# A change to a kernel

A Trainium2 kernel in raw Bass. Each change is traced through the code before it is run; then its result is given, and at the end why.

## The inputs

From the reference program:

~~~python
D_MODEL = 1024
BATCH = 1
SEQ = 512
DEPTH = 1
GRID_W = 64
HEAD_DIM_A = 128
N_Q_HEADS_A = 8
N_KV_HEADS_A = 2
ROPE_THETA = 10000.0
Q_BLOCK = 128
HEAD_DIM_B = 64
N_HEADS_PER_DIL = 4
DIL_PAIRS = ((128, 1), (512, 4), (2048, 16))
N_HEADS_B = N_HEADS_PER_DIL * len(DIL_PAIRS)
BAND_BLOCK = 64
N_REL_BUCKETS = 32
REL_MAX_DIST = 1024
D_FF = 4 * D_MODEL
D_PLE = 256
NORM_EPS = 1e-6
NEG_INF = -1e30
SPLIT_SIZES = (
    N_Q_HEADS_A * HEAD_DIM_A,
    N_KV_HEADS_A * HEAD_DIM_A,
    N_KV_HEADS_A * HEAD_DIM_A,
    N_HEADS_B * HEAD_DIM_B,
    N_HEADS_B * HEAD_DIM_B,
    N_HEADS_B * HEAD_DIM_B,
    D_MODEL,
    D_MODEL,
)
D_IN_PROJ = sum(SPLIT_SIZES)
MEM_LEN = 256
RET_HEADS = 4
RET_HEAD_DIM = 128
RET_WIDTH = RET_HEADS * RET_HEAD_DIM
DIFF_HEADS = 4
DIFF_HALF_DIM = 64
DIFF_V_DIM = 2 * DIFF_HALF_DIM
DIFF_WIDTH = DIFF_HEADS * DIFF_V_DIM
MIX_WIDTH = RET_WIDTH + DIFF_WIDTH
IN_COLS = 4 * RET_WIDTH + 3 * DIFF_WIDTH
MEM_HEADS = 4
D_FF_2 = 2816
EPS = 1e-6
def setup_inputs(seed=0):
    out = dict(first_inputs(seed))
    for name, value in second_inputs(seed + 1).items():
        if name != "x":
            out[name + "_2"] = value
    return out
def setup_inputs(seed=0):
    import zlib
    import numpy as np
    out = dict(_drawn_inputs(seed))
    spreads = {}
    factors = {'norm_mix_g': 6.079,
     'b_gate': 8.0,
     'q_norm_g': 8.0,
     'k_norm_g': 8.0,
     'norm_ple_g': 7.14,
     'norm_ffn1_2': 5.686,
     'ret_norm_2': 8.0,
     'diff_q_norm_2': 8.0,
     'diff_k_norm_2': 8.0,
     'diff_norm_2': 8.0,
     'norm_mem_q_2': 8.0,
     'norm_mem_kv_2': 8.0,
     'mem_q_norm_2': 8.0,
     'mem_k_norm_2': 8.0,
     'norm_ffn2_2': 8.0,
     'norm_out_2': 2.88}
    for name, (base, spread) in spreads.items():
        noise = np.random.default_rng([zlib.crc32(name.encode()), seed]).standard_normal(out[name].shape)
        drawn = base * np.exp(spread * noise) if base else spread * noise
        out[name] = __import__('jax').numpy.asarray(drawn.astype(out[name].dtype))
    for name, factor in factors.items():
        out[name] = (out[name] * factor).astype(out[name].dtype)
    return out
~~~

## The kernel

This version passes the check below. Parts that the changes do not touch are left out, as marked.

~~~python
import math
from contextlib import ExitStack
import concourse.bass as bass
import concourse.mybir as mybir
import numpy as np
P = 128
SEQ = 512
D = 1024
KT = D // P
F32 = mybir.dt.float32
F32R = mybir.dt.float32r
ALU = mybir.AluOpType
# ... lines 13 to 49 left out
STAT = {s: i for i, s in enumerate(STATS)}
# ... lines 51 to 81 left out
def build(nc, wstream, xT, pT, memT, gains, mats, rope, hot, relb, perm, decay, alibi, out):
    with ExitStack() as ctx:
        def sem(name):
            return ctx.enter_context(nc.semaphore(name))
        def sb(stack, name, shape, dt=F32):
            return stack.enter_context(nc.sbuf_tensor(name, shape, dt))
        gain = sb(ctx, "gain", [P, N_GAINS])
        gain2 = sb(ctx, "gain2", [P, KT])
        nmax = sb(ctx, "nmax", [P, 8])
        mx = sb(ctx, "mx", [P, 8])
        lsum = sb(ctx, "lsum", [P, 8])
        rl = sb(ctx, "rl", [P, 8])
        lam_t = sb(ctx, "lam_t", [P, 8])
        relb_s = sb(ctx, "relb_s", [33, 12])
        mat_a = sb(ctx, "mat_a", [P, 2, P])
        sb(ctx, "to_line", [P, LINE_PAD])
        x = sb(ctx, "x", [P, KT, SEQ])
        h1_hi = sb(ctx, "h1_hi", [P, KT, SEQ], F32R)
        h1_lo = sb(ctx, "h1_lo", [P, KT, SEQ], F32R)
        w_raw = sb(ctx, "w_raw", [P, RAW, KT, P])
        w_hi = sb(ctx, "w_hi", [P, 2, KT, P], F32R)
# ... lines 103 to 111 stand in the diff
        h2_hi = sb(ctx, "h2_hi", [P, KT, SEQ], F32R)
        h2_lo = sb(ctx, "h2_lo", [P, KT, SEQ], F32R)
        with ExitStack() as first:
            ar = sb(first, "arena1", [P, 41 * SEQ])
        with ExitStack() as first:
            hid_hi = sb(first, "hid_hi", [P, 16, SEQ], F32R)
            hid_lo = sb(first, "hid_lo", [P, 16, SEQ], F32R)
            pw = sb(first, "pw", [P, 4, SEQ], F32R)
        with ExitStack() as first:
# ... lines 121 to 128 stand in the diff
        def blk(t, i):
            return t[:, i * SEQ:(i + 1) * SEQ]
        def z_a(i):
            return blk(ar, i)
        va_tok = ar[:, 12 * SEQ:14 * SEQ].rearrange("p (t c) -> p t c", t=QT)
# ... lines 134 to 140 left out
        ob_T = ar[:, 38 * SEQ:40 * SEQ].rearrange("p (b t) -> p b t", b=2)
# ... lines 142 to 159 left out
        def a2(i):
            return ar2[:, i, :]
        rq0, rk0, rv0, dq0, dk0, dv0, dt0 = 0, 4, 8, 12, 16, 20, 24
# ... lines 163 to 175 left out
        st = ctx.enter_context(nc.psum_tensor("st", [P, SEQ], F32))
# ... lines 177 to 191 left out
        gain_in, mat_in, hot_in, relb_in = sem("gain_in"), sem("mat_in"), sem("hot_in"), sem("relb_in")
# ... lines 193 to 196 left out
        def s(name):
            if name not in S:
                S[name] = sem(name)
            return S[name]
# ... lines 201 to 211 left out
        def unit(pe, u, slot, dst, xh, xl, n_k=KT, start=True, stop=True, ready=None, k0=0, k1=KT, used=1, end=None):
            for half in range(2):
# ... lines 214 to 217 left out
                for k in ks:
                    if ready is not None and ready[1] + k > 0:
                        pe.wait_ge(ready[0], ready[1] + k)
                    first, last = start and k == 0, stop and k == n_k - 1
# ... lines 222 to 256 left out
        def stat_pe(pe, name, parts, waits, lhs=None, width=SEQ, to=st, free=True):
            q = STAT[name]
            if free:
                pe.wait_ge(stat_rstd if q and held(q - 1) else stat_v, q)
            for semaphore, value in waits:
                pe.wait_ge(semaphore, value)
            for j, part in enumerate(parts):
                m = nc.tensor.matmul(to[:, 0:width], ones if lhs is None else lhs, part,
                                     start=j == 0, stop=j == len(parts) - 1)
            m.then_inc(stat_sum, 1)
        def stat_act(act, name, dst, n, width=SEQ, total=None, eps="eps", ready=None):
# ... lines 268 to 277 left out
            nc.scalar.activation(vb[:, 0:width], dst, ACT.Square).then_inc(stat_sq, 1)
            act.wait_ge(stat_sq, q + 1)
            nc.scalar.activation(dst, dst, ACT.Identity, scale=-0.5 / n).then_inc(stat_half, 1)
        def stat_v_dve(dve, name, n, width=SEQ, total=None, eps=EPS):
            total = st if total is None else total
            dve.wait_ge(stat_sq, STAT[name] + 1)
            to = total if held(STAT[name]) else vb
            nc.vector.scalar_tensor_tensor(to[:, 0:width], total[:, 0:width], n * eps, vb[:, 0:width], ALU.add, ALU.mult).then_inc(stat_v, 1)
# ... lines 286 to 297 left out
        def split_act(act, tag, n, b, hi, gname, src_wait):
# ... lines 299 to 304 left out
            nc.scalar.activation(tp[b], x[:, n, :], ACT.Square).then_inc(h_sq, 1)
        def split_dve(dve, tag, n, b, hi, lo, gname):
            if hi is not None:
                dve.wait_ge(h_hi, n + (blocks0(tag) + 1))
                nc.vector.scalar_tensor_tensor(lo[:, n, :], x[:, n, :], gain[:, GAINS[gname] + n:GAINS[gname] + n + 1] if isinstance(n, int) else gain[:, bass.ds(n + GAINS[gname], 1)],
                                               hi[:, n, :].bitcast(F32), ALU.mult, ALU.subtract).then_inc(h_lo, 1)
            dve.wait_ge(h_sq, n + (blocks0(tag) + 1))
            dve.wait_ge(h_sum, n + (sums0(tag) + 1))
            nc.vector.tensor_tensor(ssum[:], tp[b], ssum[:], ALU.add).then_inc(h_sum, 1)
# ... lines 314 to 318 left out
        def residual_dve(dve, stage, coef, per_out, hi, lo, gname, pairs=KT // 2):
            nc.vector.memset(ssum[:], 0.0).then_inc(h_sum, 1)
# ... lines 321 to 360 left out
        def b_v_copy_act(act, k):
# ... lines 362 to 364 left out
            to = v_off[:, :, c * P:(c + 1) * P] if off else vb_tok[:, c // 2, :, (c % 2) * P:(c % 2 + 1) * P]
# ... lines 366 to 401 left out
        def b_add_dve(dve, c, of):
            to = ob_T[:, c, :].rearrange("p (j r) -> p r j", r=4)
# ... lines 404 to 499 left out
        def b_other_dve(dve, c):
# ... lines 501 to 515 left out
            nc.vector.tensor_tensor(w(1), w(0), tc[:, 0], ALU.subtract).then_inc(s("b_mix"), 1)
            nc.vector.tensor_tensor(w(2), w(0), oc[:, 0], ALU.subtract).then_inc(s("b_mix"), 1)
# ... lines 518 to 583 left out
        def rope_sq_act(act, j):
# ... lines 585 to 587 left out
            nc.scalar.activation(sq[:, j % 2, :], z_a(item(j)), ACT.Square).then_inc(s("a_sq"), 1)
# ... lines 589 to 592 left out
        def rope_rotate_sp(sp, j):
            sp.wait_ge(acc_read, G0["a_proj"] + item(j) + 1)
            sp.wait_ge(s("a_rot_used"), counted(j - 1))
            for q in range(4):
                sp.dma_start(rot[j % 2][32 * q:32 * q + 32, :], z_a(item(j))[32 * (q ^ 1):32 * (q ^ 1) + 32, :]).then_inc(s(f"a_rot{j % 2}"), 16)
        def rope_turn_dve(dve, j):
# ... lines 599 to 601 left out
            nc.vector.scalar_tensor_tensor(tmp[:, 0, :], z_a(item(j)), g_col(g), cos_t, ALU.mult, ALU.mult).then_inc(s("a_t1"), 1)
            dve.wait_ge(s(f"a_rot{j % 2}"), 64 * (j // 2 + 1))
            nc.vector.scalar_tensor_tensor(tmp[:, 1, :], rot[j % 2], g_col(gr), sin_t, ALU.mult, ALU.mult).then_inc(s("a_rot_used"), 1)
            dve.wait_ge(s("a_t1"), j + 1)
            dve.wait_ge(s("a_rot_used"), j + 1)
            nc.vector.tensor_tensor(tmp[:, 2, :], tmp[:, 0, :], tmp[:, 1, :], ALU.add).then_inc(s("a_t2"), 1)
        def rope_scale_dve(dve, j):
            dve.wait_ge(s("a_t2"), j + 1)
            stat_newton_dve(dve, item_stat(j), hr[:], HD_A)
            nc.vector.tensor_tensor(z_a(item(j)), tmp[:, 2, :], hr[:], ALU.mult).then_inc(s("a_roped"), 1)
# ... lines 612 to 676 left out
        def a_high_act(act):
            def high(h):
                act.wait_ge(s("a_pv"), h + 1)
                nc.scalar.copy(h2_hi[:, h, :], ob[:]).then_inc(s("a_hi"), 1)
            return high
        def a_low_dve(dve):
            def low(h):
                dve.wait_ge(s("a_hi"), h + 1)
                nc.vector.tensor_tensor(h2_lo[:, h, :], ob[:], h2_hi[:, h, :].bitcast(F32), ALU.subtract).then_inc(s("a_lo"), 1)
            return low
        def mixer_a_act(act):
# ... lines 688 to 694 left out
            def copy_pt(h, qt):
# ... lines 696 to 698 left out
                nc.scalar.copy(pt_a[:, :, qt * P:(qt + 1) * P], tp[m % 2].rearrange("p (t c) -> p t c", t=QT)).then_inc(turned_copy, 1)
            high = a_high_act(act)
            b_os_act(act, 7)
            for h in range(HEADS_A):
                exp(h, 0)
                exp(h, 1)
                if h:
                    high(h - 1)
                else:
                    for c in range(2):
                        act.wait_ge(s("a_vtr"), c + 1)
                        nc.scalar.copy(va_tok[:, :, c * P:(c + 1) * P], tp[c].rearrange("p (t c) -> p t c", t=4)).then_inc(s("a_v"), 1)
# ... lines 711 to 721 left out
                copy_pt(h, 2)
                copy_pt(h, 3)
                if h + 5 < 10:
                    rope_sq_act(act, h + 5)
# ... lines 726 to 732 stand in the diff
                dve.wait_ge(scores, WIDE0["full"] + m + 1)
                nc.vector.tensor_reduce(nmax[:, m % 4:m % 4 + 1], sc[m % 2], AX.X, ALU.max, negate=True).then_inc(row_max, 1)
            def norm(h, qt):
                m = 4 * h + qt
# ... lines 737 to 740 left out
            low = a_low_dve(dve)
            for h in range(HEADS_A):
# ... lines 743 to 746 left out
                if h:
                    low(h - 1)
# ... lines 749 to 763 left out
                if h == 0:
                    rope_turn_dve(dve, 4)
                    b_add_dve(dve, 1, ob[:])
                if h + 4 < 10:
# ... lines 768 to 777 stand in the diff
                if n % 2 == 0:
                    pe.wait_ge(w_split, 2 * u + half + 1)
                for k in range(2):
                    nc.tensor.matmul(acc[n % 2], w_hi[:, u % 2, first + k, :], h1_hi[:, k, :], start=k == 0, stop=False)
                    nc.tensor.matmul(acc[n % 2], w_hi[:, u % 2, first + k, :], h1_lo[:, k, :], start=False, stop=False)
                    m = nc.tensor.matmul(acc[n % 2], w_lo[:, u % 2, first + k, :], h1_hi[:, k, :], start=False, stop=k == 1)
                m.then_inc(w_used if n % 2 else s("ob_even"), 1)
            out1(pe, "out_a", 0, 0, h2_hi, h2_lo, ready=(s("a_lo"), 1))
            out1(pe, "out_a", 1, 1, h2_hi, h2_lo)
            out_loop(pe, "out_a", 2, 8, h2_hi, h2_lo)
        def merge_act(act):
# ... lines 789 to 796 left out
            for n in range(8):
                act.wait_ge(s("m_sum"), n + 1)
                nc.scalar.copy(h1_hi[:, n, :], tmp[:, n % 2, :]).then_inc(s("m_hi"), 1)
        def merge_dve(dve):
            nc.vector.tensor_scalar(eps_ones, ones, EPS, None, ALU.mult).then_inc(s("eps_ones"), 1)
# ... lines 802 to 810 left out
            for n in range(8):
# ... lines 812 to 814 left out
                nc.vector.tensor_tensor(tmp[:, 2, :], acc[n % 2], gate_z(n), ALU.mult).then_inc(acc_read, 1)
                dve.wait_ge(acc_read, G0["out_a"] + n + 1)
                dve.wait_ge(s("m_lo"), counted(n - 1))
                nc.vector.tensor_tensor(tmp[:, n % 2, :], tmp[:, 2, :], gate_z(8 + n), ALU.add).then_inc(s("m_sum"), 1)
                dve.wait_ge(s("m_hi"), n + 1)
                dve.wait_ge(s("m_sum"), n + 1)
                nc.vector.tensor_tensor(h1_lo[:, n, :], tmp[:, n % 2, :], h1_hi[:, n, :].bitcast(F32), ALU.subtract).then_inc(s("m_lo"), 1)
        def relu2_act(act, tag, n):
            with act.Fori(0, n // 2) as i:
                for b in range(2):
# ... lines 825 to 828 left out
                    nc.scalar.activation(sq[:, b, :], tmp[:, b, :], ACT.Square).then_inc(s("relu_sq"), 1)
                    act.wait_ge(s("relu_sq"), 2 * i + (HIDDEN0[tag] + b + 1))
                    act.nop(nofuse=True)
                    nc.scalar.copy(hid_hi[:, bass.ds(2 * i + b, 1), :], sq[:, b:b + 1, :]).then_inc(hid_hi_done, 1)
        def relu2_dve(dve, tag, n):
            with dve.Fori(0, n // 2) as i:
                for b in range(2):
                    dve.wait_ge(w_used, 4 * i + 2 * (U0[tag] + b + 1))
                    nc.vector.scalar_tensor_tensor(tmp[:, b, :], acc[b], 0.0, rstd[:], ALU.max, ALU.mult).then_inc(acc_read, 1)
                    dve.wait_ge(hid_hi_done, 2 * i + (HIDDEN0[tag] + b + 1))
                    nc.vector.tensor_tensor(hid_lo[:, bass.ds(2 * i + b, 1), :], sq[:, b:b + 1, :],
                                            hid_hi[:, bass.ds(2 * i + b, 1), :].bitcast(F32), ALU.subtract).then_inc(hid_lo_done, 1)
        p_hi, p_lo = pw[:, 0:2, :], pw[:, 2:4, :]
        gated_sum = sq[:, 0, :]
        def ple_pe(pe):
            pe.wait_ge(s("p_lo"), 2)
            for n in range(KT):
                pe.wait_ge(s("p_x"), counted(n - 1))
                for j in range(2 + KT):
# ... lines 848 to 851 left out
                    if j < 2:
                        to, xh, xl, k, first, last = sc[n % 2], p_hi, p_lo, j, j == 0, j == 1
                    else:
                        to, xh, xl, k, first, last = acc[n % 2], h1_hi, h1_lo, j - 2, j == 2, j == 1 + KT
# ... lines 856 to 868 left out
        def p_split_act(act):
            act.wait_ge(acc_read, G0["ff1b"] + 16)
            act.dma_start(tmp[:, 0:2, :], pT).then_inc(s("p_in"), 16)
            act.wait_ge(s("p_in"), 16)
            for c in range(2):
                nc.scalar.copy(p_hi[:, c, :], tmp[:, c, :]).then_inc(s("p_hi"), 1)
        def p_split_dve(dve):
            for c in range(2):
                dve.wait_ge(s("p_hi"), c + 1)
                nc.vector.tensor_tensor(p_lo[:, c, :], tmp[:, c, :], p_hi[:, c, :].bitcast(F32), ALU.subtract).then_inc(s("p_lo"), 1)
        def ple_act(act):
            stat_act(act, "ple", rstd[:], D)
            for n in range(KT):
                act.wait_ge(acc_read, G0["ple_gate"] + n + 1)
                nc.scalar.activation(tmp[:, n % 2, :], tmp[:, n % 2, :], ACT.Sigmoid).then_inc(s("p_gate"), 1)
# ... lines 884 to 887 left out
                nc.scalar.copy(h2_hi[:, n, :], tp[0]).then_inc(h_hi, 1)
                act.wait_ge(s("p_sum2"), n)
                nc.scalar.activation(tp[1], x[:, n, :], ACT.Square, scale=g_col("final", n)).then_inc(s("p_sq2"), 1)
                act.wait_ge(h_sum, sums0("ple_gate") + n)
                nc.scalar.activation(ob[:], x[:, n, :], ACT.Square).then_inc(h_sq, 1)
            ln_exp_tables()
            stat_act(act, "f1", rstd[:], D, eps="eps_sq")
        def ple_dve(dve):
            stat_dve(dve, "ple", rstd[:], D)
            nc.vector.memset(ssum[:], 0.0).then_inc(h_sum, 1)
            def gate(n):
# ... lines 899 to 902 left out
                nc.vector.tensor_tensor(tmp[:, n % 2, :], acc[n % 2], rstd[:], ALU.mult).then_inc(acc_read, 1)
            gate(0)
            for n in range(KT):
                dve.wait_ge(s("p_gate"), n + 1)
                nc.vector.tensor_tensor(sc[n % 2], tmp[:, n % 2, :], sc[n % 2], ALU.mult).then_inc(s("p_add"), 1)
# ... lines 908 to 912 left out
                nc.vector.tensor_tensor(h2_lo[:, n, :], tp[0], h2_hi[:, n, :].bitcast(F32), ALU.subtract).then_inc(h_lo, 1)
# ... lines 914 to 921 left out
                nc.vector.tensor_tensor(ssum[:], ob[:], ssum[:], ALU.add).then_inc(h_sum, 1)
            stat_dve(dve, "f1", rstd[:], D, eps=EPS * EPS)
        def pairs_act(act, tag, pairs):
            with act.Fori(0, pairs) as i:
                act.wait_ge(acc_read, 2 * i + (G0[tag] + 1))
                act.nop(nofuse=True)
                nc.scalar.activation(tmp[:, 0, :], tmp[:, 0, :], ACT.Silu).then_inc(pair_silu, 1)
                act.wait_ge(pair_mul, i + (MUL0[tag] + 1))
                act.nop(nofuse=True)
                nc.scalar.copy(hid_hi[:, bass.ds(i, 1), :], tmp[:, 2:3, :]).then_inc(hid_hi_done, 1)
        def pairs_dve(dve, tag, pairs):
            with dve.Fori(0, pairs) as i:
                dve.wait_ge(pair_mul, i + MUL0[tag])
                dve.wait_ge(w_used, 4 * i + 2 * (U0[tag] + 1))
                nc.vector.tensor_tensor(tmp[:, 0, :], acc[0], rstd[:], ALU.mult).then_inc(acc_read, 1)
                dve.wait_ge(w_used, 4 * i + 2 * (U0[tag] + 2))
                nc.vector.tensor_tensor(tmp[:, 1, :], acc[1], rstd[:], ALU.mult).then_inc(acc_read, 1)
                dve.wait_ge(pair_silu, i + (MUL0[tag] + 1))
                dve.wait_ge(acc_read, 2 * i + (G0[tag] + 2))
                nc.vector.tensor_tensor(tmp[:, 2, :], tmp[:, 0, :], tmp[:, 1, :], ALU.mult).then_inc(pair_mul, 1)
                dve.wait_ge(hid_hi_done, i + (HIDDEN0[tag] + 1))
                nc.vector.tensor_tensor(hid_lo[:, bass.ds(i, 1), :], tmp[:, 2:3, :],
                                        hid_hi[:, bass.ds(i, 1), :].bitcast(F32), ALU.subtract).then_inc(hid_lo_done, 1)
# ... lines 945 to 951 left out
        def last_out_pe(pe):
# ... lines 953 to 958 left out
            for c in range(2):
                stat_pe(pe, ("out", "out1")[c], [ssum[:, half_cols(c)]], [(h_sum, sums0("f2out_b") + KT + 1 + c)], width=HALF,
                        to=last_sum[c], free=not c)
        def last_out_act(act):
            n = KT - 1
            split_act(act, "f2out_b", n - 1, 0, None, None, (acc_read, G0["f2out_b"] + n))
            for c in range(2):
                act.wait_ge(s("last_x"), c + 1)
                act.wait_ge(h_sum, sums0("f2out_b") + n + c)
                nc.scalar.activation(tp[1 - c][:, 0:HALF], x[:, n, half_cols(c)], ACT.Square).then_inc(h_sq, 1)
            for c in range(2):
                stat_act(act, ("out", "out1")[c], rstd[:, half_cols(c)], D, width=HALF, total=last_sum[c])
        def last_out_dve(dve):
# ... lines 972 to 976 left out
            for c in range(2):
# ... lines 978 to 985 left out
                nc.vector.tensor_tensor(ssum[:, half_cols(c)], tp[1 - c][:, 0:HALF], ssum[:, half_cols(c)], ALU.add).then_inc(h_sum, 1)
# ... lines 987 to 995 left out
        def swiglu_pe(pe, f, src_tag, stat, xh, xl):
            if f == "f1":
# ... lines 998 to 1006 left out
                nc.tensor.matmul(st[:], eps_ones, ssum[:], start=False, stop=True).then_inc(stat_sum, 1)
                part(pe, "f1in_a", 1, 2, 8, 1, ready)
                nc.tensor.matmul(sc[0], ones, ssum[:], start=True, stop=True).then_inc(stat_sum, 1)
# ... lines 1010 to 1043 left out
            if f == "f1":
                residual_dve(dve, f + "out_b", 0.5, 1, hi, lo, gname)
            else:
                residual_dve(dve, f + "out_b", 0.5, 1, hi, lo, gname, 3)
                last_out_dve(dve)
# ... lines 1049 to 1055 stand in the diff
                pe.wait_ge(s("r_xc"), 4)
            for t in range(4):
                m = nc.tensor.transpose((ob if h == 3 else tp[1])[:, t * P:(t + 1) * P], a2(32)[:, t * P:(t + 1) * P], ident)
            m.then_inc(s("d_vtr"), 1)
        def d_v_copy_act(act, h):
            act.wait_ge(s("d_vtr"), h + 1)
            nc.scalar.copy(a2(dv0 + h), ob[:] if h == 3 else tp[1]).then_inc(s("d_v"), 1)
        def d_norm_dve(dve, j):
            stat_newton_dve(dve, d_stat_name(j), hr[:], 64)
            d_qk_dve(dve, j)
        def d_qk_dve(dve, j):
            z = a2((dq0, dk0)[j % 2] + j // 2)
# ... lines 1068 to 1070 left out
        p_d = [[a2(28), a2(29)], [sc[1], tp[1]]]
# ... lines 1072 to 1083 left out
        def retention_pe(pe):
# ... lines 1085 to 1091 left out
            for h in range(4):
                score(h, 0)
                score(h, 1)
                if h:
                    out1(pe, "diff_proj", 4 * h, 0, h1_hi, h1_lo)
                else:
                    out1(pe, "diff_proj", 1, 1, h1_hi, h1_lo)
                score(h, 2)
                score(h, 3)
                if h:
                    d_stat_pe(pe, 2 * h - 2)
                    out1(pe, "diff_proj", 4 * h + 1, 1, h1_hi, h1_lo)
                else:
                    out1(pe, "diff_proj", 2, 0, h1_hi, h1_lo)
# ... lines 1106 to 1108 left out
                for kt in range(QT):
                    m = nc.tensor.matmul(ob[:, kt * P:SEQ], a2(rv0 + h)[:, kt * P:(kt + 1) * P],
# ... lines 1111 to 1113 left out
                if h:
                    d_stat_pe(pe, 2 * h - 1)
                if h:
                    out1(pe, "diff_proj", 4 * h + 2, 0, h1_hi, h1_lo)
# ... lines 1118 to 1124 stand in the diff
        def ret_low_dve(dve, h):
            dve.wait_ge(s("r_hi"), h + 1)
            dve.wait_ge(s("r_m"), h + 1)
            nc.vector.tensor_tensor(h2_lo[:, h, :], tmp[:, 2, :], h2_hi[:, h, :].bitcast(F32), ALU.subtract).then_inc(s("r_lo"), 1)
        def retention_act(act):
            def dsq(j):
# ... lines 1131 to 1137 stand in the diff
                ln_exp_tables()
                if h:
# ... lines 1140 to 1148 stand in the diff
                    ret_high_act(act, h)
        def retention_dve(dve):
            dve.wait_ge(s("decay_in"), 16)
            def dec(h, kt):
                dve.wait_ge(s("r_scores"), 4 * h + kt + 1)
                dve.wait_ge(s("r_pv"), h)
                n = SEQ - kt * P
                nc.vector.tensor_tensor(sd[:, SD_OFF[kt]:SD_OFF[kt] + n], sc[kt % 2][:, 0:n], a2(dt0 + h)[:, 0:n],
                                        ALU.mult).then_inc(s("r_dec"), 1)
            def dnorm(j):
                stat_v_dve(dve, d_stat_name(j), 64)
                d_norm_dve(dve, j)
            for h in range(4):
                dve.wait_ge(s("r_m"), h)
                scaled1(dve, "diff_proj", 4 * h, a2(31))
                if h == 0:
                    dec(0, 0)
                    dec(0, 1)
                    scaled1(dve, "diff_proj", 1, a2(dq0))
                dec(h, 2)
                dec(h, 3)
                if h:
                    dnorm(2 * h - 2)
                    scaled1(dve, "diff_proj", 4 * h + 1, a2(dq0 + h))
                else:
                    scaled1(dve, "diff_proj", 2, a2(dk0))
                dve.wait_ge(s("r_pv"), h + 1)
                dve.wait_ge(s("r_m"), h)
                nc.vector.tensor_copy(tmp[:, 1, :], ob[:]).then_inc(s("r_xc"), 1)
                if h:
# ... lines 1179 to 1184 stand in the diff
                dve.sem_inc(s("d_vraw"), 1)
                if h < 3:
                    dec(h + 1, 0)
                    dec(h + 1, 1)
                else:
                    dve.wait_ge(s("alibi_in"), 16)
                    d_scored_dve(dve, 0, 0, 0)
                    d_scored_dve(dve, 0, 0, 1)
                stat_dve(dve, f"gn{h}", hr[:], 128)
                if h < 3:
# ... lines 1195 to 1200 stand in the diff
            dve.wait_ge(s("r_y"), h + 1)
            dve.sem_inc(hr_used, 1)
        def ret_gate_dve(dve, h):
            dve.wait_ge(s("r_silu"), h + 1)
# ... lines 1205 to 1210 stand in the diff
            act.wait_ge(s("mem_in"), 16)
            for n in range(8):
                act.wait_ge(s("mem_sum"), n)
                nc.scalar.activation(sq[:, n % 2, 0:MEM], mem_raw[:, n, :], ACT.Square).then_inc(s("mem_sq"), 1)
            stat_act(act, "mem", rstd_mem, D, width=MEM)
            for n in range(8):
                act.wait_ge(s("mem_n"), n + 1)
                nc.scalar.copy(mem_hi[:, n, :], mem_raw[:, n, :]).then_inc(s("mem_hi"), 1)
        def ret_proj_pe(pe):
            out1(pe, "ret_proj", 0, 0, h1_hi, h1_lo, ready=(h_lo, blocks0("f1out_b") + 1))
            stat_pe(pe, "mix", [ssum[:]], [(h_sum, sums0("f1out_b") + KT + 1)])
            out1(pe, "ret_proj", 1, 1, h1_hi, h1_lo)
            out_loop(pe, "ret_proj", 2, 6, h1_hi, h1_lo)
            ret_v_turn_pe(pe, 0)
            out1(pe, "ret_proj", 6, 0, h1_hi, h1_lo)
            stat_pe(pe, "mem", [ssum[:, 0:MEM]], [(s("mem_sum"), KT + 1)], width=MEM)
            for u in range(7, 12):
                out1(pe, "ret_proj", u, u % 2, h1_hi, h1_lo)
# ... lines 1229 to 1244 left out
        def ret_proj_dve(dve):
            nc.vector.memset(ssum[:, 0:MEM], 0.0).then_inc(s("mem_sum"), 1)
            for u in range(12):
                scaled1(dve, "ret_proj", u, a2(dv0 + u) if u < 4 else a2(u - 4))
                if 6 <= u <= 9:
                    ret_v_dve(dve, u - 6)
                if 1 <= u <= 4:
                    for n in range(2 * u - 2, 2 * u):
                        dve.wait_ge(s("mem_sq"), n + 1)
                        dve.wait_ge(s("mem_sum"), n + 1)
                        nc.vector.tensor_tensor(ssum[:, 0:MEM], ssum[:, 0:MEM], sq[:, n % 2, 0:MEM], ALU.add).then_inc(s("mem_sum"), 1)
# ... lines 1256 to 1261 left out
                if u >= 8:
                    for n in range(2 * u - 16, 2 * u - 14):
                        dve.wait_ge(s("mem_hi"), n + 1)
                        nc.vector.tensor_tensor(mem_lo[:, n, :], mem_raw[:, n, :], mem_hi[:, n, :].bitcast(F32),
                                                ALU.subtract).then_inc(s("mem_lo"), 1)
        k_squares = [a2(31), a2(32)]
# ... lines 1268 to 1274 stand in the diff
            q = k_squares[h % 2]
            stat_pe(pe, f"mk{h}", [q[:, 0:MEM], q[:, MEM:2 * MEM]], [(s("mk_sq"), h + 1)], width=MEM)
        def k_sq_act(act, h):
            act.wait_ge(acc_read, G0["mem_k"] + 2 * h + 2)
            if h >= 2:
                act.wait_ge(stat_sum, STAT[f"mk{h - 2}"] + 1)
            nc.scalar.activation(k_squares[h % 2].rearrange("p (b t) -> p b t", b=2), mem_k[:, 2 * h:2 * h + 2, :],
                                 ACT.Square).then_inc(s("mk_sq"), 1)
# ... lines 1283 to 1311 left out
        def diff_pe(pe):
            def score(h, qt, m):
# ... lines 1314 to 1319 left out
                nc.tensor.matmul(d_score_to(qt, m)[:, 0:(qt + 1) * P], a2(dq0 + h)[64 * m:64 * m + 64, qt * P:(qt + 1) * P],
                                 a2(dk0 + h)[64 * m:64 * m + 64, 0:(qt + 1) * P], start=True, stop=True).then_inc(scores, 1)
# ... lines 1322 to 1353 left out
        def diff_act(act):
# ... lines 1355 to 1366 left out
            def copy_pt(h, qt):
# ... lines 1368 to 1370 left out
                nc.scalar.copy(pt_2[:, 0:qt + 1, qt * P:(qt + 1) * P],
                               tp[0][:, 0:(qt + 1) * P].rearrange("p (t c) -> p t c", c=P)).then_inc(turned_copy, 1)
            def o_copy(h):
                act.wait_ge(s("d_pv"), h + 1)
                act.wait_ge(s("d_y"), h)
                nc.scalar.copy(tmp[:, 0, :], ob[:]).then_inc(s("d_o"), 1)
# ... lines 1377 to 1382 stand in the diff
            def v_copy(c):
                act.wait_ge(w_used, 2 * (U0["mem_v"] + 4 * c + 4))
                for t in range(2):
                    nc.scalar.copy(mv_tok[:, t, c * SEQ:(c + 1) * SEQ], acc[t]).then_inc(acc_read, 1)
            def high(h):
                act.wait_ge(s("d_y"), h + 1)
                nc.scalar.copy(h2_hi[:, 4 + h, :], tmp[:, 1, :]).then_inc(s("d_hi"), 1)
# ... lines 1390 to 1392 left out
            for tile in range(4 * QT):
# ... lines 1394 to 1404 left out
                if h > 1 and qt == 1:
                    high(h - 2)
# ... lines 1407 to 1418 left out
        def diff_dve(dve):
# ... lines 1420 to 1434 left out
            def o_scale(h):
                dve.wait_ge(s("d_o"), h + 1)
                dve.wait_ge(s("d_lo"), h)
                nc.vector.scalar_tensor_tensor(tmp[:, 1, :], tmp[:, 0, :], g_col("do"), hr[:], ALU.mult, ALU.mult).then_inc(s("d_y"), 1)
                dve.wait_ge(s("d_y"), h + 1)
                dve.sem_inc(hr_used, 1)
            def o_low(h):
                dve.wait_ge(s("d_hi"), h + 1)
                nc.vector.tensor_tensor(h2_lo[:, 4 + h, :], tmp[:, 1, :], h2_hi[:, 4 + h, :].bitcast(F32), ALU.subtract).then_inc(s("d_lo"), 1)
            for tile in range(4 * QT):
                h, qt = divmod(tile, QT)
                inverse(h, qt)
                if tile < 4 * QT - 1:
# ... lines 1448 to 1453 stand in the diff
                if tile == 0:
                    ret_norm_dve(dve, 3)
                if tile == 1:
                    ret_gate_dve(dve, 3)
# ... lines 1458 to 1492 left out
        def mix_out_dve(dve):
            nc.vector.memset(ssum[:], 0.0).then_inc(h_sum, 1)
# ... lines 1495 to 1576 left out
        def mem_act(act):
            stat_act(act, "memq", rstd[:], D)
            def q_sq(n):
# ... lines 1580 to 1582 left out
                nc.scalar.activation(sq[:, n % 2, :], a2(12 + n), ACT.Square).then_inc(s("mq_sq"), 1)
# ... lines 1584 to 1590 left out
            def copy_pt(h, qt):
# ... lines 1592 to 1594 left out
                nc.scalar.copy(pt_2[:, 0:2, qt * P:(qt + 1) * P], tp[m % 2][:, 0:MEM].rearrange("p (t c) -> p t c", t=2)).then_inc(turned_copy, 1)
            def high(h, c):
                act.wait_ge(s("n_pv"), 2 * h + c + 1)
                nc.scalar.copy(h2_hi[:, 2 * h + c, :], (ob, st)[c][:]).then_inc(s("n_hi"), 1)
# ... lines 1599 to 1621 left out
        def mem_dve(dve):
# ... lines 1623 to 1638 left out
            def low(h, c):
                dve.wait_ge(s("n_hi"), 2 * h + c + 1)
                nc.vector.tensor_tensor(h2_lo[:, 2 * h + c, :], (ob, st)[c][:], h2_hi[:, 2 * h + c, :].bitcast(F32), ALU.subtract).then_inc(s("n_lo"), 1)
# ... lines 1642 to 1649 left out
            for h in range(4):
# ... lines 1651 to 1665 left out
                low(h, 0)
                low(h, 1)
            residual_dve(dve, "mem_o", 1.0, 1, h1_hi, h1_lo, "norm_ffn2_2")
        block = ctx.enter_context(nc.Block())
        @block.sync
        def _(sp):
            sp.dma_start(gain[:], gains).then_inc(gain_in, 16)
            def first_half(j, half):
                ks = slice(4 * half, 4 * half + 4)
                sp.dma_start(w_raw[:, j, ks, :], wstream[j][:, ks, :]).then_inc(w_first[j][half], 16)
            def x_tile(n):
                sp.dma_start(x[:, n, :], xT[:, n, :]).then_inc(x_in[n], 16)
# ... lines 1678 to 1681 left out
            first_half(0, 1)
            x_tile(2)
            x_tile(3)
            first_half(1, 1)
            for n in range(4, KT):
# ... lines 1687 to 1693 stand in the diff
            sp.dma_start(perm_s, perm).then_inc(s("perm_in"), 16)
            for j in range(4, RAW):
                sp.dma_start(w_raw[:, j], wstream[j]).then_inc(w_landed[j], 16)
            for u in range(RAW, 8 * RAW):
                sp.wait_ge(w_split, split_count(u - RAW, 1))
                sp.dma_start(w_raw[:, u % RAW], wstream[u]).then_inc(w_landed[u % RAW], 16)
                if u in ROPE_LOAD:
                    rope_rotate_sp(sp, ROPE_LOAD[u])
            with sp.Fori(8, UNITS // RAW) as i:
                for j in range(RAW):
                    sp.wait_ge(w_split, 2 * RAW * i + 2 * (j - RAW) + 2)
                    sp.dma_start(w_raw[:, j], wstream[RAW * i + j]).then_inc(w_landed[j], 16)
            for c in range(2):
                for n in range(KT):
                    sp.wait_ge(s("y_done"), KT * c + n + 1)
                    sp.dma_start(out[:, n, half_cols(c)], x[:, n, half_cols(c)]).then_inc(s("stored"), 16)
            sp.wait_ge(s("stored"), 32 * KT)
        def split_half(pool, raw, slot, half, order):
# ... lines 1712 to 1714 left out
            nc.gpsimd.tensor_tensor(w_lo[:, slot, ks, :], w_raw[:, raw, ks, :], w_hi[:, slot, ks, :].bitcast(F32),
                                    ALU.subtract).then_inc(w_split, 1)
# ... lines 1717 to 1735 left out
        def _(pe):
# ... lines 1737 to 1740 left out
            pe.wait_ge(mat_in, 32)
# ... lines 1742 to 1751 left out
            for n in range(3, 18):
                out1(pe, "b_proj", n, n % 2, h1_hi, h1_lo)
                if n == 8:
                    pe.wait_ge(s("row_copied"), 2)
                    pe.wait_ge(s("lam_dve"), 1)
                    nc.tensor.matmul(sc[1][:, 0:2], ones, lam_t[:, 0:2], start=True, stop=True).then_inc(s("lam_sum"), 1)
# ... lines 1758 to 1781 left out
        def _(act):
# ... lines 1783 to 1787 left out
            for n in range(KT):
                act.wait_ge(x_in[n], 16)
                nc.scalar.activation(h1_hi[:, n, :], x[:, n, :], ACT.Identity, scale=g_col("norm_mix_g", n)).then_inc(h_hi, 1)
                for m in SQUARE_AFTER.get(n, []):
                    act.wait_ge(h_sum, m)
                    nc.scalar.activation(sq_x[m % 2], x[:, m, :], ACT.Square).then_inc(h_sq, 1)
# ... lines 1794 to 1832 left out
        def _(dve):
            nc.vector.memset(relb_s[32:33, :], 1.0).then_inc(s("relb_one"), 1)
            nc.vector.memset(ssum[:], 0.0).then_inc(h_sum, 1)
# ... lines 1836 to 1853 left out
            for n in range(KT):
                dve.wait_ge(h_hi, n + 1)
                nc.vector.scalar_tensor_tensor(h1_lo[:, n, :], x[:, n, :], g_col("norm_mix_g", n), h1_hi[:, n, :].bitcast(F32),
                                               ALU.mult, ALU.subtract).then_inc(h_lo, 1)
                for m in SQUARE_AFTER.get(n, []):
                    dve.wait_ge(h_sq, m + 1)
                    dve.wait_ge(h_sum, m + 1)
                    nc.vector.tensor_tensor(ssum[:], sq_x[m % 2], ssum[:], ALU.add).then_inc(h_sum, 1)
# ... lines 1862 to 1869 left out
            nc.vector.tensor_tensor(lam_t[:, 2:3], lam_t[:, 1:2], lam_t[:, 0:1], ALU.subtract).then_inc(s("lam_dve"), 1)
            dve.wait_ge(s("lam_dve"), 2)
            nc.vector.tensor_scalar(lam_t[:, 3:4], lam_t[:, 2:3], LAM_INIT, None, ALU.subtract).then_inc(s("lam_dve"), 1)
# ... lines 1873 to 2072 left out
~~~

## The check

Each version is built for the chip and then run in the instruction-level simulator with its race detector on. The run must end, and the outputs must be finite and agree with the reference within bounds. A version can fail by a data race, a semaphore race, a deadlock, NaN or inf, wrong values, a read of memory that it has not written, or a refusal by the build. The simulator fills memory that was never written with NaN and refuses most reads of bytes that still belong to an earlier tile.

## Change 1, to the kernel above

~~~diff
--- before.py
+++ after.py
@@ -103,9 +103,13 @@
         w_lo = sb(ctx, "w_lo", [P, 2, KT, P], F32R)
         rstd = sb(ctx, "rstd", [P, SEQ])
         hr = sb(ctx, "hr", [P, SEQ])
-        ssum = sb(ctx, "ssum", [P, SEQ])
+        with ExitStack() as first:
+            ssum = sb(first, "ssum", [P, SEQ])
+        ssum_low = sb(ctx, "ssum_low", [P, SEQ], F32R)
         vb = sb(ctx, "vb", [P, SEQ])
-        sq = sb(ctx, "sq", [P, 2, SEQ])
+        with ExitStack() as first:
+            sq = sb(first, "sq", [P, 2, SEQ])
+        sq_low = sb(ctx, "sq_low", [P, 2, SEQ], F32R)
         tmp = sb(ctx, "tmp", [P, 3, SEQ])
         with ExitStack() as first:
             btmp = sb(first, "btmp", [P, 16 * SEQ])
@@ -121,8 +125,10 @@
             ar2 = sb(first, "arena2", [P, 33, SEQ])
             mem_hi = sb(first, "mem_hi", [P, KT, MEM], F32R)
             mem_lo = sb(first, "mem_lo", [P, KT, MEM], F32R)
-            mat_b = sb(first, "mat_b", [P, 2, P])
-        ident, ones, ones64, rotm = mat_a[:, 0, :], mat_a[:, 1, :], mat_b[:, 0, :], mat_b[:, 1, :]
+            mat_b = sb(first, "mat_b", [P, 1, P])
+            mats_r = sb(first, "mats_r", [P, 2, P], F32R)
+        ident, ones, ones64 = mat_a[:, 0, :], mat_a[:, 1, :], mat_b[:, 0, :]
+        ones_r, ones64_r = mats_r[:, 0, :], mats_r[:, 1, :]
         def g_col(name, i=0):
             c = GAINS[name]
             return gain[:, c + i:c + i + 1]
@@ -726,7 +732,7 @@
             act.wait_ge(w_used, 2 * (U0["gates"] + 16))
             act.wait_ge(s("b_add"), 2)
             for c in range(2):
-                nc.scalar.copy(h1_hi[:, c, :], ob_T[:, c, :]).then_inc(s("m_obhi"), 1)
+                nc.scalar.copy(h1_hi[:, c, :], ob_T[:, c, :]).then_inc(s("halves_hi"), 1)
         def mixer_a_dve(dve):
             def top(h, qt):
                 m = 4 * h + qt
@@ -768,10 +774,10 @@
                     rope_scale_dve(dve, h + 4)
                 scaled1(dve, "gates", 2 * h + 1, gate_z(2 * h + 1))
             for c in range(2):
-                dve.wait_ge(s("m_obhi"), c + 1)
-                nc.vector.tensor_tensor(h1_lo[:, c, :], ob_T[:, c, :], h1_hi[:, c, :].bitcast(F32), ALU.subtract).then_inc(s("m_oblo"), 1)
+                dve.wait_ge(s("halves_hi"), c + 1)
+                nc.vector.tensor_tensor(h1_lo[:, c, :], ob_T[:, c, :], h1_hi[:, c, :].bitcast(F32), ALU.subtract).then_inc(s("halves_lo"), 1)
         def merge_pe(pe):
-            pe.wait_ge(s("m_oblo"), 2)
+            pe.wait_ge(s("halves_lo"), 2)
             for n in range(8):
                 u, half, first = U0["out_b"] + n // 4, (n // 2) % 2, 4 * ((n // 2) % 2) + 2 * (n % 2)
                 pe.wait_ge(acc_read, counted(G0["out_b"] + n - 1))
@@ -1049,7 +1055,12 @@
         def d_stat_name(j):
             return ("dq", "dk")[j % 2] + str(j // 2)
         def d_stat_pe(pe, j):
-            stat_pe(pe, d_stat_name(j), [sq[:, j % 2, :]], [(s("d_sq"), j + 1)], lhs=ones64)
+            halves_stat_pe(pe, d_stat_name(j), h2_hi[:, 5 + j % 2, :], sq_low[:, j % 2, :], 3 * (j // 2) + 1 + j % 2, ones64_r)
+        def halves_stat_pe(pe, name, high, low, i, lhs):
+            stat_pe(pe, name, [high, low], [(s("halves_hi"), 4 + i + 1), (s("halves_lo"), 2 + i + 1)], lhs=lhs)
+        def sq_low_dve(dve, i, to, whole, high):
+            dve.wait_ge(s("halves_hi"), 4 + i + 1)
+            nc.vector.tensor_tensor(to, whole, high.bitcast(F32), ALU.subtract).then_inc(s("halves_lo"), 1)
         def d_v_turn_pe(pe, h):
             pe.wait_ge(s("d_vraw"), h + 1)
             if h == 3:
@@ -1118,7 +1129,7 @@
                 if h:
                     d_v_turn_pe(pe, h - 1)
                 out1(pe, "diff_proj", 4 * h + 3, 1, h1_hi, h1_lo)
-                stat_pe(pe, f"gn{h}", [ssum[:]], [(s("r_sq"), h + 1)])
+                halves_stat_pe(pe, f"gn{h}", h2_hi[:, 7, :], ssum_low[:], 3 * h, ones_r)
         def ret_high_act(act, h):
             act.wait_ge(s("r_m"), h + 1)
             nc.scalar.copy(h2_hi[:, h, :], tmp[:, 2, :]).then_inc(s("r_hi"), 1)
@@ -1131,7 +1142,9 @@
                 act.wait_ge(acc_read, G0["diff_proj"] + 4 * (j // 2) + 2 + j % 2)
                 if j >= 2:
                     act.wait_ge(stat_sum, counted(STAT[d_stat_name(j - 2)] + 1))
-                nc.scalar.activation(sq[:, j % 2, :], a2((dq0, dk0)[j % 2] + j // 2), ACT.Square).then_inc(s("d_sq"), 1)
+                z = a2((dq0, dk0)[j % 2] + j // 2)
+                nc.scalar.activation(sq[:, j % 2, :], z, ACT.Square).then_inc(s("d_sq"), 1)
+                nc.scalar.activation(h2_hi[:, 5 + j % 2, :], z, ACT.Square).then_inc(s("halves_hi"), 1)
             for h in range(4):
                 act.wait_ge(acc_read, G0["diff_proj"] + 4 * h + 1)
                 nc.scalar.activation(a2(31), a2(31), ACT.Silu).then_inc(s("r_silu"), 1)
@@ -1140,9 +1153,10 @@
                     stat_act(act, d_stat_name(2 * h - 2), hr[:], 64)
                     stat_act(act, d_stat_name(2 * h - 1), hr[:], 64)
                     d_v_copy_act(act, h - 1)
-                dsq(2 * h)
                 act.wait_ge(s("r_xc"), h + 1)
                 nc.scalar.activation(ssum[:], tmp[:, 1, :], ACT.Square).then_inc(s("r_sq"), 1)
+                nc.scalar.activation(h2_hi[:, 7, :], tmp[:, 1, :], ACT.Square).then_inc(s("halves_hi"), 1)
+                dsq(2 * h)
                 dsq(2 * h + 1)
                 stat_act(act, f"gn{h}", hr[:], 128)
                 if h < 3:
@@ -1179,6 +1193,10 @@
                     dnorm(2 * h - 1)
                 if h:
                     scaled1(dve, "diff_proj", 4 * h + 2, a2(dk0 + h))
+                dve.wait_ge(s("r_sq"), h + 1)
+                sq_low_dve(dve, 3 * h, ssum_low[:], ssum[:], h2_hi[:, 7, :])
+                dve.wait_ge(s("d_sq"), 2 * h + 1)
+                sq_low_dve(dve, 3 * h + 1, sq_low[:, 0, :], sq[:, 0, :], h2_hi[:, 5, :])
                 dve.wait_ge(s("d_vtr"), h)
                 scaled1(dve, "diff_proj", 4 * h + 3, a2(32))
                 dve.wait_ge(acc_read, G0["diff_proj"] + 4 * h + 4)
@@ -1195,6 +1213,8 @@
                     ret_norm_dve(dve, h)
                     ret_gate_dve(dve, h)
                     ret_low_dve(dve, h)
+                dve.wait_ge(s("d_sq"), 2 * h + 2)
+                sq_low_dve(dve, 3 * h + 2, sq_low[:, 1, :], sq[:, 1, :], h2_hi[:, 6, :])
         def ret_norm_dve(dve, h):
             dve.wait_ge(s("r_xc"), h + 1)
             nc.vector.scalar_tensor_tensor(tmp[:, 0, :], tmp[:, 1, :], g_col("ret"), hr[:], ALU.mult, ALU.mult).then_inc(s("r_y"), 1)
@@ -1205,6 +1225,8 @@
             dve.wait_ge(s("r_lo"), h)
             nc.vector.tensor_tensor(tmp[:, 2, :], tmp[:, 0, :], a2(31), ALU.mult).then_inc(s("r_m"), 1)
         def mem_in_act(act):
+            nc.scalar.copy(ones_r, ones).then_inc(s("halves_hi"), 1)
+            nc.scalar.copy(ones64_r, ones64).then_inc(s("halves_hi"), 1)
             act.dma_start(mem_raw, memT).then_inc(s("mem_in"), 16)
             act.dma_start(ar2[:, dt0:dt0 + 4, :], decay).then_inc(s("decay_in"), 16)
             act.dma_start(alibi_s, alibi).then_inc(s("alibi_in"), 16)
@@ -1268,7 +1290,7 @@
         def diff_stat_pe(pe, tile):
             name, h = DIFF_STAT[tile], int(DIFF_STAT[tile][2])
             if name[:2] == "do":
-                stat_pe(pe, name, [sq[:, h % 2, :]], [(s("d_osq"), h + 1)])
+                halves_stat_pe(pe, name, h2_hi[:, 7, :], sq_low[:, h % 2, :], 12 + h, ones_r)
             else:
                 d_stat_pe(pe, 6 + (name == "dk3"))
         def k_stat_pe(pe, h):
@@ -1377,6 +1399,8 @@
             def o_sq(h):
                 act.wait_ge(s("d_o"), h + 1)
                 nc.scalar.activation(sq[:, h % 2, :], tmp[:, 0, :], ACT.Square).then_inc(s("d_osq"), 1)
+                if h < 3:
+                    nc.scalar.activation(h2_hi[:, 7, :], tmp[:, 0, :], ACT.Square).then_inc(s("halves_hi"), 1)
             def stat_of(tile):
                 name = DIFF_STAT[tile]
                 stat_act(act, name, hr[:], 128 if name[:2] == "do" else 64)
@@ -1448,6 +1472,9 @@
                     d_scored_dve(dve, (tile + 1) // QT, (tile + 1) % QT, 0)
                     d_scored_dve(dve, (tile + 1) // QT, (tile + 1) % QT, 1)
                 combine(h, qt)
+                if h and qt == 1:
+                    dve.wait_ge(s("d_osq"), h)
+                    sq_low_dve(dve, 11 + h, sq_low[:, (h - 1) % 2, :], sq[:, (h - 1) % 2, :], h2_hi[:, 7, :])
                 if tile < 8:
                     dve.wait_ge(w_used, 2 * (U0["mem_k"] + tile + 1))
                     nc.vector.tensor_copy(mem_k[:, tile, :], acc[tile % 2][:, 0:MEM]).then_inc(acc_read, 1)
@@ -1687,7 +1714,7 @@
                 x_tile(n)
             sp.dma_start(w_raw[:, 2], wstream[2]).then_inc(w_landed[2], 16)
             sp.dma_start(mat_a[:], mats[:, 0:2, :]).then_inc(mat_in, 16)
-            sp.dma_start(mat_b[:], mats[:, 2:4, :]).then_inc(mat_in, 16)
+            sp.dma_start(mat_b[:], mats[:, 2:3, :]).then_inc(mat_in, 16)
             sp.dma_start(w_raw[:, 3], wstream[3]).then_inc(w_landed[3], 16)
             sp.dma_start(hot_s, hot).then_inc(hot_in, 16)
             sp.dma_start(relb_s[0:32, :], relb).then_inc(relb_in, 16)
~~~

### Trace

1. The hunks, in order.
- Allocation: `ssum` and `sq` move into closed `first` stacks. New F32R tensors `ssum_low` [128,512] and `sq_low` [128,2,512] are allocated right after each.
- `mat_b` shrinks to [P,1,P]. `mats_r` [P,2,P] F32R is new, viewed as `ones_r` and `ones64_r`. `rotm` is dropped.
- `m_obhi` becomes `halves_hi` and `m_oblo` becomes `halves_lo` in the mixer and in `merge_pe`.
- `d_stat_pe` sums a high part (`h2_hi[:, 5 + j % 2]`) and a low part (`sq_low`) through `halves_stat_pe`. `sq_low_dve` is new.
- The `gn{h}` statistic uses `h2_hi[:, 7]` and `ssum_low`, and no longer waits on `r_sq`.
- `dsq` gains a second Square into `h2_hi[:, 5 + j % 2]`.
- `retention_act` moves `dsq(2 * h)` behind the `ssum` Square and adds a Square into `h2_hi[:, 7]`.
- `retention_dve` gains three `sq_low_dve` calls per head.
- `mem_in_act` gains two copies into `mats_r`, each incrementing `halves_hi`.
- The `do` statistic goes through halves with index 12 + h. `o_sq` writes `h2_hi[:, 7]` for h < 3. `diff_dve` adds a low at `qt == 1`.
- The `mat_b` DMA loads `mats[:, 2:3, :]`.

2. Space. A tensor in a closed stack is freed, so `ssum_low` takes the 2048 bytes of `ssum` and `sq_low` takes the 4096 bytes of `sq`. Growth there is 0. The low is computed in place: read `ssum`, write `ssum_low`, same start, full overlap, elementwise. The `arena2` group goes from 1024 bytes to 512 + 1024, so 512 more. It holds 33·2048 + 2·8·256·4 + 1536 = 67584 + 16384 + 1536 = 85504 bytes. `arena1` is 41·2048 = 83968 bytes and `hid_hi`, `hid_lo`, `pw` take 36·2048 = 73728. `mat_b` sits at offset 83968, just past `arena1`, as before. `mats_r` covers 84480 to 85504, also past both aliases, so nothing else printed writes those bytes.

3. Counts on `halves_hi`. The mixer gives 1 and 2, and the `mem_in_act` copies give 3 and 4. For each h, ScalarE then issues the gn Square (i = 3h), dq (3h+1) and dk (3h+2). So h = 0 gives 5, 6, 7 and h = 3 gives 14, 15, 16. `o_sq(0..2)` gives 17, 18, 19. The wait `4 + i + 1` matches: i = 0 is 5, i = 11 is 16, i = 12 is 17. All increments come from one engine. `ones_r` and `ones64_r` are written before value 5, which the first PE reader waits on.

4. Counts on `halves_lo`. The mixer gives 1 and 2. VectorE issues i = 3h, 3h+1, 3h+2 in order, giving 3 + i, and PE waits `2 + i + 1`. In `diff_dve`, h = 1 at `qt == 1` uses i = 12 and `sq[:, 0]`, which matches `do0` (index 12, `sq_low[:, 0]`). h = 3 uses i = 14, matching `do2`. `d_stat_pe(j)`: j = 0 gives 1, j = 1 gives 2, j = 7 gives 11. All indices agree. No producer exists for i = 15. Whether `do3` is in `DIFF_STAT` or handled in the tail is in left-out lines; the `h < 3` guard is consistent with a tail that uses plain `sq`.

5. Can the new waits form a cycle? Trip h = 1. VectorE, after `scaled1(6)`, waits `r_sq` ≥ 2. ScalarE reaches that Square after `stat_act` dq0 and dk0, `d_v_copy_act(0)` and `r_xc` ≥ 2. `d_v_copy_act(0)` needs `d_vtr` ≥ 1 from `d_v_turn_pe(0)`. That follows `out1(6)` and needs `d_vraw` ≥ 1, which was given in trip 0. PE's `d_stat_pe(1)` needs `halves_lo` ≥ 5 (i = 2), issued at the end of VectorE trip 0. That needs `d_sq` ≥ 2 from `dsq(1)`, which precedes `stat_act gn0`. `dsq(2)` needs `acc_read` of unit 5 and `stat_sum` of dq0, both earlier. PE's gn1 comes after `out1(7)` and needs i = 3, issued before `scaled1(7)`. The chain runs forward, with no cycle.

6. Is `h2_hi[:, 7]` or `ssum` rewritten under a reader in retention? ScalarE's gn Square of trip h+1 follows `stat_act gn{h}`, which consumes the gn{h} total. PE increments `stat_sum` on the last matmul, after reading both `h2_hi[:, 7]` and `ssum_low`, and after `halves_lo`. The wait in `stat_act` is left out, but its result depends on that total. VectorE's read of `ssum` is ordered after the Square that writes it by `dve.wait_ge(s("r_sq"), h + 1)`, and its read of the high part by `halves_hi`.

7. Is `h2_hi[:, 5/6]` or `sq` rewritten under a reader in `dsq`? For j ≥ 2, `act.wait_ge(stat_sum, ... STAT[d_stat_name(j - 2)] + 1)` covers PE's reads. It also covers VectorE's in-place low, since PE waited on `halves_lo`. For j = 0 and 1, the earlier readers of `sq` (the mem sums) and of `h2_hi` (the f1 input) precede `acc_read` of `diff_proj`. The two Squares in `dsq` read the same `z` and write different buffers. The later rewrite of `z` by `d_qk_dve` follows the statistic, which follows `halves_hi`.

8. `high(h)` writes `h2_hi[:, 4 + h]`. Under `if h > 1 and qt == 1: high(h - 2)`, slot 4 is written at tile 9 and slot 5 at tile 13. Slot 5 was last read by dq3 on PE. `high(1)` waits `d_y` ≥ 2, which needs the `do1` scale in `hr`, and that comes later in the statistic chain than dq3. Slots 6 and 7 are written in the tail. `high(3)` waits `d_y` ≥ 4, after `do2` has finished with slot 7.

9. New reader of `tmp[:, 0]` in `o_sq`: is the second Square ordered before the next writer? `o_copy(h+1)` waits `d_y` ≥ h+1. `o_scale(h)` reads `hr` from `do{h}`, whose matmul waited `halves_hi` ≥ 17 + h, so that pair is closed. Slot 7 across heads: `o_sq(h+1)` waits `d_o` ≥ h+2, which follows `d_y` ≥ h+1 and therefore `do{h}`. For h = 0, slot 7 was last read by gn3, and `o_sq(0)` follows `stat_act gn3` on ScalarE. `sq[:, 0]` under dq3 was already a PE-read hazard. Its ordering is in left-out lines, and the new VectorE access precedes that same matmul.

10. Timing in `diff_dve`. At tile 5, VectorE waits `d_osq` ≥ 1 and `halves_hi` ≥ 17 after `combine(1, 1)`. `o_sq(0)` needs only `d_pv` ≥ 1 and `o_copy(0)`. Its place in the ScalarE loop and the tile of `do0` are left out. Since `high(0)` sits at tile 9, the square, statistic and scale fall between tiles 4 and 9, which fits a low at tile 5.

11. Operands. Both matmul operands are F32R, as with `w_hi` and `h1_hi`. The F32R parts are written by ScalarE and VectorE, not by DMA. Ones are exact in the reduced type. High plus low equals the fp32 square up to the rounding of low. `start=j == 0, stop=j == 1` forms one group in `st`. No printed line uses `rotm`; the rotation is done by DMA in `rope_rotate_sp`. `mat_in` still reaches 32. After the in-place low, `ssum` is next reset by `mix_out_dve`'s memset under its own name. `sq` is rewritten by Squares before each read.

12. Weighing. No fault follows from the printed lines: counts match, no cycle appears, and each reuse is closed by a semaphore chain. The riskiest new access is the reuse of `h2_hi[:, 7]` and the aliased `sq_low` in the diff phase. It is closed by `act.wait_ge(s("d_y"), h)` in `o_copy` and by the `halves_lo` wait in `halves_stat_pe`. Remaining risk lies in the left-out tile schedule, `mix_out_dve`'s memset ordering and total space. The version is expected to pass.

Verdict before the run: it passes the check (chance of passing: 72 in 100).

### Result

The version passed the check. It also gave the right result on a Trainium2 chip.

## Why change 1 passed

A near version read memory that it had not written, or went out of bounds:

~~~text
RuntimeError: Attempt to read data for sbuf tensor mat_ar (id: 15) accessed memory that's potentially conflicting with
  - mat_a (line 87, 
~~~

From that version to this one (the hunks that bear on the fault; one other is left out):

~~~diff
--- before.py
+++ after.py
@@ -94,7 +94,5 @@
         lam_t = sb(ctx, "lam_t", [P, 8])
         relb_s = sb(ctx, "relb_s", [33, 12])
-        with ExitStack() as first:
-            mat_a = sb(first, "mat_a", [P, 2, P])
-        mat_ar = sb(ctx, "mat_ar", [P, 2, P], F32R)
+        mat_a = sb(ctx, "mat_a", [P, 2, P])
         sb(ctx, "to_line", [P, LINE_PAD])
         x = sb(ctx, "x", [P, KT, SEQ])
@@ -128,9 +126,8 @@
             mem_hi = sb(first, "mem_hi", [P, KT, MEM], F32R)
             mem_lo = sb(first, "mem_lo", [P, KT, MEM], F32R)
-            with ExitStack() as second:
-                mat_b = sb(second, "mat_b", [P, 2, P])
-            mat_br = sb(first, "mat_br", [P, 2, P], F32R)
-        ident, ones, ones64, rotm = mat_a[:, 0, :], mat_a[:, 1, :], mat_b[:, 0, :], mat_b[:, 1, :]
-        ones_r, ones64_r = mat_ar[:, 1, :], mat_br[:, 0, :]
+            mat_b = sb(first, "mat_b", [P, 1, P])
+            mats_r = sb(first, "mats_r", [P, 2, P], F32R)
+        ident, ones, ones64 = mat_a[:, 0, :], mat_a[:, 1, :], mat_b[:, 0, :]
+        ones_r, ones64_r = mats_r[:, 0, :], mats_r[:, 1, :]
         def g_col(name, i=0):
             c = GAINS[name]
@@ -1061,7 +1058,7 @@
             halves_stat_pe(pe, d_stat_name(j), h2_hi[:, 5 + j % 2, :], sq_low[:, j % 2, :], 3 * (j // 2) + 1 + j % 2, ones64_r)
         def halves_stat_pe(pe, name, high, low, i, lhs):
-            stat_pe(pe, name, [high, low], [(s("halves_hi"), 2 + i + 1), (s("halves_lo"), 2 + i + 1)], lhs=lhs)
+            stat_pe(pe, name, [high, low], [(s("halves_hi"), 4 + i + 1), (s("halves_lo"), 2 + i + 1)], lhs=lhs)
         def sq_low_dve(dve, i, to, whole, high):
-            dve.wait_ge(s("halves_hi"), 2 + i + 1)
+            dve.wait_ge(s("halves_hi"), 4 + i + 1)
             nc.vector.tensor_tensor(to, whole, high.bitcast(F32), ALU.subtract).then_inc(s("halves_lo"), 1)
         def d_v_turn_pe(pe, h):
@@ -1229,4 +1226,6 @@
             nc.vector.tensor_tensor(tmp[:, 2, :], tmp[:, 0, :], a2(31), ALU.mult).then_inc(s("r_m"), 1)
         def mem_in_act(act):
+            nc.scalar.copy(ones_r, ones).then_inc(s("halves_hi"), 1)
+            nc.scalar.copy(ones64_r, ones64).then_inc(s("halves_hi"), 1)
             act.dma_start(mem_raw, memT).then_inc(s("mem_in"), 16)
             act.dma_start(ar2[:, dt0:dt0 + 4, :], decay).then_inc(s("decay_in"), 16)
~~~

The weak place was the new F32R stationary operands `ones_r` and `ones64_r`. The deciding rule comes from the message and the check: most reads under one tensor's name are refused while the bytes still belong to another tensor.

In the near version `mat_a` sat in a closed stack, so `mat_ar` took the same 1024 bytes per partition. The DMA filled them as `mat_a`, and its diff shows no write under `mat_ar`. `ones_r` was `mat_ar[:, 1, :]`. The message names `mat_ar` against `mat_a` but no instruction. The refused read is likely the `gn0` matmul, the first user of `ones_r`. `mat_br` over `mat_b` had the same form; that read was likely never reached.

This version gives `mats_r` its own bytes and fills it under its own name with `nc.scalar.copy(ones_r, ones)` and `nc.scalar.copy(ones64_r, ones64)`. These are increments 3 and 4 of `halves_hi`. The wait moved from `2 + i + 1` to `4 + i + 1`, so `gn0` waits for 5. The Trainium skill's page "PSUM — Partial Sum Buffer" states that the ScalarE queue is strict FIFO.

`ssum_low` and `sq_low` are aliases too. `sq_low_dve` writes each under its own name, and PE reads it only after `halves_lo` reaches `2 + i + 1`. The near version on a chip: not run.

The trace in hindsight. Step 3 decided it: both copies land "before value 5", which the first PE reader waits on. Steps 2 and 4 gave `mats_r` its own bytes (84480 to 85504) and matched each low to its reader. Step 12 ranked `h2_hi[:, 7]` riskiest, while the near version broke on the F32R ones.

Steps 4 (`do3`), 6 (the wait in `stat_act`), 8, 9 and 10 (statistic order, tile schedule) rested on left-out lines. No step checked what orders ScalarE's reads of `ones` and `ones64` after the `mat_in` DMAs; only PE's wait is printed. The pass settles that, the memset ordering and the space for this build.

To carry over. When a change adds an F32R twin of an fp32 tensor, check whether a closed stack puts it on the same bytes, and find the instruction that writes it under the new name before its first read. If that write increments a shared semaphore, recount every wait on it.
